# A change to a kernel

A Trainium2 kernel in raw Bass. Each change is traced through the code before it is run; then its result is given, and at the end why.

## The inputs

From the reference program:

~~~python
D_MODEL = 1024
BATCH = 1
SEQ = 512
DEPTH = 1
DEC_BATCH = 8
DEC_SEQ = 1
PAST_LEN = 4096
PAGE_SIZE = 128
D_MIX = D_MODEL
D_NSA = D_MIX // 2
D_CONV = D_MIX - D_NSA
HEAD_DIM = 64
N_HEADS = D_NSA // HEAD_DIM
N_KV = 2
GQ = N_HEADS // N_KV
CONV_W = 3
CMP_STRIDE = 16
CMP_RATIO = 2
CMP_LEN = CMP_STRIDE * CMP_RATIO
CMP_HIDDEN = 2 * HEAD_DIM
SLC_LEN = 64
N_SELECT = 16
WINDOW = 512
WIN_QBLOCK = 128
SLC_QBLOCK = 32
N_BUCKETS = 32
MAX_DISTANCE = 128
N_GROUPS = 4
N_EXP = 8
TOP_K = 2
D_FF = 256
ALPHA = (2 * DEPTH) ** 0.25
BETA = (8 * DEPTH) ** -0.25
NEG = -1e30
FORCE = 1e6
N_IN = D_NSA + 6 * N_KV * HEAD_DIM + 3 * N_HEADS + 3 * D_CONV
kernel_name = 'hymba_conv_nsa_hmoe_decode_step'
~~~

The reference program's inputs, by name, type and shape:

~~~text
x_prompt: float32 [1, 512, 1024]
x_sample: float32 [8, 1, 1024]
cache_kv: float32 [1, 320, 128, 4, 2, 64]
page_table: int32 [8, 32]
cache_win: float32 [1, 8, 512, 2, 2, 64]
state_conv: float32 [1, 8, 2, 512]
w_in: float32 [1, 1024, 2840]
conv_w: float32 [1, 3, 512]
pe_k: float32 [1, 32, 64]
pe_v: float32 [1, 32, 64]
w_ck1: float32 [1, 32, 64, 128]
w_ck2: float32 [1, 128, 64]
w_cv1: float32 [1, 32, 64, 128]
w_cv2: float32 [1, 128, 64]
g_nsa: float32 [1, 512]
g_conv: float32 [1, 512]
w_out: float32 [1, 1024, 1024]
ln1_g: float32 [1, 1024]
ln1_b: float32 [1, 1024]
w_rg: float32 [1, 1024, 4]
b_rg: float32 [1, 4]
w_re: float32 [1, 1024, 32]
b_re: float32 [1, 32]
w_eg: float32 [1, 4, 8, 1024, 256]
w_eu: float32 [1, 4, 8, 1024, 256]
w_ed: float32 [1, 4, 8, 256, 1024]
ln2_g: float32 [1, 1024]
ln2_b: float32 [1, 1024]
rel_bias: float32 [32, 8]
~~~

## The kernel

This version passes the check below. Parts that the changes do not touch are left out, as marked.

~~~python
from contextlib import ExitStack
import math
import numpy as np
import concourse.bass as bass
from concourse import mybir
F32 = mybir.dt.float32
I32 = mybir.dt.int32
U32 = mybir.dt.uint32
ACT = mybir.ActivationFunctionType
ALU = mybir.AluOpType
AX = mybir.AxisListType.X
ds = bass.ds
# ... lines 13 to 18 left out
QT = SEQ // P
TT = QT + 1
HD, NKV, GQ = 64, 2, 4
NH = NKV * GQ
# ... lines 23 to 38 left out
EX = NG * NE
# ... lines 40 to 48 left out
CAP = 96
PASSES = -(-TOK // CAP)
SLOTS = PASSES * EX
# ... lines 52 to 66 left out
def constants():
# ... lines 68 to 77 left out
    c["sel_b"] = (k == 2 * b + g // GQ).reshape(16, -1)
# ... lines 79 to 92 left out
    c["slot_iota"] = np.tile(np.arange(SLOTS), (P, 1))
# ... lines 94 to 103 left out
class Own:
    def __init__(self, engine, sem):
        self.engine, self.sem, self.n, self.turn = engine, sem, 0, None
# ... lines 107 to 109 left out
    def settle(self):
        self.engine.wait_ge(self.sem, self.n if self.turn is None else self.turn + self.n)
    def enter(self, turn, per):
        self.turn, self.start, self.per = turn * per, self.n, per
    def leave(self, turns):
        assert self.n - self.start == self.per, (self.n - self.start, self.per)
        self.turn, self.n = None, self.start + turns * self.per
# ... lines 117 to 121 left out
def project(nc, ctx, io, psum, long, mid):
    def sb(name, shape, dt=F32):
        return ctx.enter_context(nc.sbuf_tensor(name, shape, dt))
    def sem(name):
        return ctx.enter_context(nc.semaphore(name))
# ... lines 127 to 145 left out
    pg_i = sb("pg_i", [16, 16], I32)
# ... lines 147 to 162 left out
    mt_cc, mt_cb = sem("mt_cc"), sem("mt_cb")
# ... lines 164 to 177 left out
    def _(sp):
# ... lines 179 to 181 left out
        for c in range(2):
            for g in range(NKV):
                for i in range(2):
                    col = g * GQ * HD + (2 * c + i) * HD
# ... lines 186 to 192 left out
        with sp.Fori(0, CT // 2) as pair:
            ct = pair * 2
            for s in range(2):
                sp.wait_ge(mtile, ct * 3 + 8 + 3 * s)
                for n, part in enumerate((2, 1, 0)):
                    sp.dma_start(wring[:, s, :, n * P:(n + 1) * P],
                                 w_in[:, :, ds(ct * P + O_CONV + part * DG + s * P, P)]
# ... lines 200 to 215 left out
    def _(act):
        act.dma_start(long.consts[:, :], io.c0).then_inc(consts_loaded, 16)
# ... lines 218 to 259 left out
                    act.copy(mid.xTp[par * HD:(par + 1) * HD, 2 * i + g, :, :], src).then_inc(relaid, 1)
        act.wait_ge(relaid, 8)
        with act.Fori(0, CT) as ct:
# ... lines 263 to 269 stand in the diff
        pe.wait_ge(consts_loaded, 32)
        pe.wait_ge(x_loaded, 16 * TT)
        for t in range(TT):
# ... lines 273 to 288 left out
        def small_transposes():
            pe.wait_ge(small_loaded, 16 * 8)
            for ct in range(CT):
                pe.transpose(psum[:, 6, 16 * ct:16 * ct + 16], rows_in[0:16, ct * P:(ct + 1) * P], ident[0:16, 0:16])
                pe.transpose(psum[:, 6, 64 + 3 * ct:67 + 3 * ct], small_in[0:3, ct * P:(ct + 1) * P], ident[0:3, 0:3])
# ... lines 294 to 351 left out
        with pe.Fori(0, CT // 2) as pair:
            ct = pair * 2
            for s in range(2):
                pe.wait_ge(w_loaded[s], ct * 24 + 16 * (5 + 3))
                for n, bank in enumerate((4, 0, 2)):
# ... lines 357 to 365 stand in the diff
        for ct in range(CT):
            last = pe.transpose(psum[0:10, 6, ct * P:(ct + 1) * P], ukeep[:, ct, :], ident)
        last.then_inc(misc_made, 1)
    @block.vector
    def _(dve):
# ... lines 371 to 418 left out
        for g in range(NKV):
            rows = slice(g * HD, (g + 1) * HD)
            own.did(dve.tensor_copy(long.q8[rows, :, g * GQ:(g + 1) * GQ],
# ... lines 422 to 428 left out
        own.did(dve.tensor_copy(long.kT[:, 0, :], kvT[:, 2, :]))
        own.did(dve.tensor_copy(long.kT[:, 1, :], kvT[:, 4, :]))
        dve.wait_ge(relaid, 8)
# ... lines 432 to 447 stand in the diff
            own.did(dve.tensor_scalar(acc[:, SEQ:TOK], u[:, 2 + SEQ:], taps[2], None, ALU.mult))
            own.settle()
            own.did(dve.scalar_tensor_tensor(acc[:, 0:SEQ], u[:, 1:1 + SEQ], taps[1], acc[:, 0:SEQ], ALU.mult, ALU.add))
# ... lines 451 to 454 left out
            dve.tensor_copy(ukeep[:, ds(ct, 1), :], u[:, SEQ:SEQ + 10].unsqueeze(1)).then_inc(u_made, 1)
            dve.wait_ge(u_made, ct + 1)
            dve.wait_ge(mtile, ct * 3 + 14)
            own.settle()
            z = long.zT[:, ds(ct, 1), :].rearrange("p a n -> p (a n)")
            own.did(dve.tensor_tensor(z[:, 0:HALF], psum[:, 2, 0:HALF], acc[:, 0:HALF], ALU.mult))
            dve.tensor_tensor(z[:, HALF:TOK], psum[:, 3, 0:HALF], acc[:, HALF:TOK], ALU.mult).then_inc(mt_cb, 1)
# ... lines 462 to 469 left out
def compress(nc, ctx, io, psum, long, mid):
    def sb(name, shape, dt=F32):
        return ctx.enter_context(nc.sbuf_tensor(name, shape, dt))
    def sem(name):
        return ctx.enter_context(nc.semaphore(name))
# ... lines 475 to 493 left out
    c_made, c_act, c_dve = sem("c_made"), sem("c_act"), sem("c_dve")
    h_made, h_act = sem("h_made"), sem("h_act")
    o_made, o_dve = sem("o_made"), sem("o_dve")
    b_made, b_dve = sem("b_made"), sem("b_dve")
# ... lines 498 to 505 left out
    USES = 7
# ... lines 507 to 515 left out
    PLAN = schedule()
    TICKET = {use: n for n, use in enumerate(use for s in range(9) for use in PLAN[s])}
    SOFT = {use[:2]: n for n, use in enumerate(sorted(
        (use for use in TICKET if use[2] == (0 if use[0] == "c" else 1)), key=TICKET.get))}
    @block.sync
    def _(sp):
# ... lines 522 to 526 left out
        def window(b, u, landed):
            sp.dma_start(wraw[:, u, :, :].rearrange("p t c -> p (t c)"),
                         io.cache_win[ds(b, 1)].rearrange("b (p t) c -> (b p) (t c)", t=4)
                         ).then_inc(win_loaded[u], 16)
            sp.wait_ge(win_loaded[u], landed)
            sp.dma_start(wraw[0:1, u, 0, :], io.fresh[ds(b, 1), 4 * KVW:]).then_inc(win_new[u], 16)
        for u in range(2):
            window(u, u, 16)
# ... lines 535 to 541 stand in the diff
        with pool.Fori(0, DB // 2 - 1) as pair:
            b = pair * 2
            for u in range(2):
# ... lines 545 to 548 left out
    def _(pe):
# ... lines 550 to 556 left out
        def transposes(b, unit, fills):
            u, n = unit // 2, unit % 2
            if n == 0 and 0 in fills:
                for h in range(2):
# ... lines 561 to 567 stand in the diff
                                            mid.raw[:, 2 * u + h, 2 * f + j, n * KVW:(n + 1) * KVW], ident)
# ... lines 569 to 576 stand in the diff
                                     cT[:, unit % 2, g, j, r:r + NCMP], start=r + j == 0, stop=r + j == JP)
            last.then_inc(h_made, 1)
        def output(b, s):
# ... lines 580 to 586 stand in the diff
            else:
                for h in range(2):
                    m = P if h == 0 else NCMP - P
                    last = pe.matmul(psum[0:m, 6, h * KVW + g * HD:h * KVW + (g + 1) * HD],
                                     hid[:, s % 2, h * P:h * P + m], w2[:, 1, :], start=True, stop=True)
            if g == 1:
# ... lines 593 to 599 stand in the diff
                pe.wait_ge(win_new[u], b * 8 + 16)
                for n in range(4):
                    last = pe.transpose(psum[:, 7, n * P:(n + 1) * P], wraw[:, u, n, 0:KVW], ident)
            elif (kind, i) == ("w", 1):
# ... lines 604 to 610 stand in the diff
                for n in range(4 if kind == "w" else 2):
                    m = NCMP - P if kind == "c" and n == 1 else P
                    last = pe.matmul(psum[0:m, 7, n * NH:(n + 1) * NH], sc[:, x, n * P:n * P + m],
                                     ident[0:NH, 0:NH], start=True, stop=True)
            elif kind == "w":
                for g in range(NKV):
                    for n in range(4):
                        last = pe.matmul(psum[0:HD, 7, g * GQ:(g + 1) * GQ],
# ... lines 619 to 625 stand in the diff
                        last = pe.matmul(psum[0:HD, 7, g * GQ:(g + 1) * GQ], vc[0:m, n, g * HD:(g + 1) * HD],
                                         pT[0:m, 0, n * NH + g * GQ:n * NH + (g + 1) * GQ], start=n == 0, stop=n == 1)
            last.then_inc(b_made, 1)
        with pe.Fori(0, DB // 2) as pair:
            b = pair * 2
            transposes(b, 0, range(JP))
            for s in range(8):
# ... lines 633 to 637 left out
                for kind, u, i in PLAN[s]:
                    use(b, kind, u, i)
            output(b, 7)
            for kind, u, i in PLAN[8]:
                use(b, kind, u, i)
# ... lines 643 to 654 left out
        last.then_inc(o_made, 1)
    @block.scalar
    def _(act):
        act.wait_ge(bias_read, 1)
        def rows_in(b, unit, fills):
            for f in fills:
                act.wait_ge(c_made, b * 16 + 8 * unit + f + 1)
                for g in range(NKV):
                    for j in range(2):
# ... lines 664 to 669 stand in the diff
            for s in range(8):
                if s < 6:
                    rows_in(b, s // 2 + 1, range(4 * (s % 2) + 1, 4 * (s % 2) + 4, 2))
# ... lines 673 to 676 left out
                for kind, u, i in PLAN[s] + (PLAN[8] if s == 7 else []):
                    if (kind, i) in (("c", 0), ("w", 1)):
                        x = 0 if kind == "c" else 1
                        m = NCMP if kind == "c" else WIN
                        act.wait_ge(neg_max, b * 2 + SOFT[kind, u] + 1)
# ... lines 682 to 692 left out
    def _(dve):
# ... lines 694 to 696 left out
        def rows_in(b, unit, fills):
            for f in fills:
                dve.wait_ge(c_made, b * 16 + 8 * unit + f + 1)
                for g in range(NKV):
                    for j in range(2):
                        last = dve.tensor_copy(cT[j * HD:(j + 1) * HD, unit % 2, g, f, :],
                                               psum[g * HD:(g + 1) * HD, f % 4, j * CHUNKS:(j + 1) * CHUNKS])
                last.then_inc(c_dve, 1)
        def output(b, s):
            u, n, g = s // 4, s % 4 // 2, s % 2
            if g == 1:
                dve.wait_ge(o_made, b * 2 + 2 * u + n + 1)
                if n == 0:
                    dve.tensor_copy(kc[:, 0:NCMP], psum[:, 6, 0:NCMP]).then_inc(o_dve, 1)
                else:
                    own.did(dve.tensor_copy(vc[:, 0, :], psum[:, 6, 0:KVW]))
                    dve.tensor_copy(vc[0:NCMP - P, 1, :], psum[0:NCMP - P, 6, KVW:2 * KVW]).then_inc(o_dve, 1)
        def use(b, kind, u, i):
            dve.wait_ge(b_made, b * USES + TICKET[kind, u, i] + 1)
            x = 0 if kind == "c" else 1
            if (kind, i) == ("w", 0):
                dve.tensor_copy(kwT[:, :], psum[:, 7, :]).then_inc(b_dve, 1)
            elif (kind, i) in (("c", 0), ("w", 1)):
                m = NCMP if kind == "c" else WIN
# ... lines 721 to 727 stand in the diff
                own.settle()
                dve.tensor_scalar(sc[:, x, 0:m], ex[:, x, 0:m], st[:, x, 2:3], None, ALU.mult).then_inc(prob_made, 1)
            elif (kind, i) == ("w", 2):
                dve.tensor_copy(pT[:, 1, 0:4 * NH], psum[:, 7, 0:4 * NH]).then_inc(b_dve, 1)
# ... lines 732 to 738 stand in the diff
                    own.did(dve.tensor_reduce(long.pgT[0:m, n, ds(b * 2 + 2 * u, 2)],
                                              pT[0:m, 0, n * NH:(n + 1) * NH].rearrange("p (g r) -> p g r", g=NKV),
# ... lines 741 to 746 stand in the diff
            rows_in(b, 0, range(0, JP, 2))
            for u in range(2):
                dve.tensor_copy(q8[:, u, :], long.q8[:, ds(b + u, 1), :].rearrange("p a h -> p (a h)")
                                ).then_inc(q_staged, 1)
            for s in range(8):
# ... lines 752 to 755 left out
                for kind, u, i in PLAN[s]:
                    use(b, kind, u, i)
            output(b, 7)
            for kind, u, i in PLAN[8]:
                use(b, kind, u, i)
        own.leave(DB // 2)
        dve.wait_ge(o_made, 2 * DB + 1)
        own.did(dve.tensor_copy(long.kcp[:, :], psum[:, 6, 0:PCMP]))
        own.did(dve.tensor_copy(long.vcp[:, :], psum[0:PCMP, 6, P:2 * P]))
def select(nc, ctx, io, psum, long):
    def sb(name, shape, dt=F32):
        return ctx.enter_context(nc.sbuf_tensor(name, shape, dt))
    def sem(name):
        return ctx.enter_context(nc.semaphore(name))
    R = DB * NKV
# ... lines 771 to 774 left out
    blk_i = sb("blk_i", [R, 16], I32)
    page_i = sb("page_i", [R, 16], I32)
# ... lines 777 to 782 left out
    tab_i = sb("tab_i", [DB, PAGES], I32)
# ... lines 784 to 862 left out
def attend(nc, ctx, io, psum, long):
    def sb(name, shape, dt=F32):
        return ctx.enter_context(nc.sbuf_tensor(name, shape, dt))
    def sem(name):
        return ctx.enter_context(nc.semaphore(name))
    ITEMS = NKV * QT
    RING = 4
# ... lines 870 to 879 left out
    sel_stage = sb("sel_stage", [P, RING, NKV * 8], I32)
    apart = sb("apart_d", [P, 1])
# ... lines 882 to 891 left out
    t_made, t_act, t_dve = sem("t_made"), sem("t_act"), sem("t_dve")
    o_made, o_read = sem("o_made_d"), sem("o_read_d")
    gathered = [sem(f"sel_gathered{s}") for s in range(RING)]
    fresh_in = [sem(f"sel_fresh{s}") for s in range(RING)]
    staged = sem("sel_staged")
    k_made, k_act, k_dve = sem("k_made"), sem("k_act"), sem("k_dve")
    q_staged = sem("sel_q")
    y_made, y_biased, y_max, y_exp, y_prob = sem("y_made"), sem("y_biased"), sem("y_max"), sem("y_exp"), sem("y_prob")
    p_made, p_read = sem("p_made"), sem("p_read")
    v_made, v_read = sem("v_made"), sem("v_read")
# ... lines 902 to 907 left out
    def _(sp):
        hankel = bass.AP(io.vhan.tensor, 0, [[1, P], [HCOLS, NH], [1, HW]])
        sp.dma_start(skew[:, :, :], hankel).then_inc(skew_loaded, 16)
        for b in range(RING):
# ... lines 912 to 918 stand in the diff
    @block.gpsimd
# ... lines 920 to 926 stand in the diff
                pool.tensor_tensor(apart[:, 0:1], long.consts[:, 0:1], long.consts[:, 1:2], ALU.add)
                for g in range(NKV):
                    for j in range(8):
                        m = P if j < 7 else SLC
                        pool.indirect_dma_start(
                            sel[0:m, s, g, j, :], None, io.cache_rows,
                            bass.IndirectOffsetOnAxis(ap=sel_stage[0:m, s, g * 8 + j:g * 8 + j + 1], axis=0)
# ... lines 934 to 939 stand in the diff
            for x in range(2):
                pe.matmul(psum[:, 2 * (n % 2) + x, 0:w], qs[rows, t * P:(t + 1) * P], long.kT[rows, x, 0:w],
# ... lines 942 to 944 left out
        def transposes(r, n):
            g, t, w = item(n)
            pe.wait_ge(s_exp, r * ITEMS + n + 1)
            pe.wait_ge(c_biased, r * ITEMS + min(n + 2, ITEMS))
# ... lines 949 to 951 left out
                    last = pe.transpose(psum[:, 5 + x, k * P:(k + 1) * P], pr[:, n % 2, x, k * P:(k + 1) * P], ident)
            last.then_inc(t_made, 1)
# ... lines 954 to 961 stand in the diff
                    pe.matmul(psum[:, 7, x * HD:(x + 1) * HD], prT[:, n % 2, x, k * P:(k + 1) * P],
                              long.kvtok[:, k, col:col + HD], start=k == 0, stop=k == t)
            pe.matmul(psum[:, 7, 2 * HD:3 * HD], pcT[:, n % 2, :], long.vcp[:, g * HD:(g + 1) * HD],
# ... lines 965 to 978 stand in the diff
            pe.wait_ge(gathered[s % RING], 256 * (b // RING + 1))
            pe.wait_ge(fresh_in[s % RING], 32 * (b // RING + 1))
# ... lines 981 to 990 left out
        def sample_scores(b):
# ... lines 992 to 997 left out
            pe.matmul(psum[0:NH, 5, 0:SELK - 512], q8[:, b % 2, :], ksT[:, b % 2, 512:SELK],
                      start=True, stop=True).then_inc(y_made, 1)
        def sample_values(b):
# ... lines 1001 to 1010 left out
            for g in range(NKV):
                for j in range(8):
                    m = P if j < 7 else SLC + 1
                    last = pe.matmul(psum[0:HD, 7, g * GQ:(g + 1) * GQ],
# ... lines 1015 to 1021 stand in the diff
                sample_scores(b)
            if b:
# ... lines 1024 to 1030 left out
    def _(act):
        def exps(r, n):
            g, t, w = item(n)
            act.wait_ge(s_max, r * ITEMS + n + 1)
# ... lines 1035 to 1038 left out
                           bias=st[:, n % 4, 2, 0:1], accum_out=st[:, n % 4, 2, 1:2]).then_inc(s_exp, 1)
        def rows_in(r, n):
            g, t, w = item(n)
# ... lines 1042 to 1048 stand in the diff
                rows_in(r, n)
                if n + 1 < ITEMS:
                    exps(r, n + 1)
# ... lines 1052 to 1057 left out
                act.wait_ge(y_max, b + 1)
                act.activation(sc[:, b % 2, 0:SELK], sc[:, b % 2, 0:SELK], ACT.Exp, bias=ss[:, b % 2, 0:1],
                               accum_out=ss[:, b % 2, 1:2]).then_inc(y_exp, 1)
# ... lines 1061 to 1066 stand in the diff
            s, k = r * ITEMS + n, n % 4
            dve.wait_ge(s_made, s + 1)
            dve.tensor_tensor(pc[:, n % 2, 0:PCMP], psum[:, 4, 0:PCMP], bc[:, g, t, :], ALU.add).then_inc(c_biased, 1)
# ... lines 1070 to 1080 left out
        def rows_in(r, n):
            g, t, w = item(n)
            dve.wait_ge(t_made, r * ITEMS + n + 1)
            own.did(dve.tensor_copy(pcT[:, n % 2, :], psum[0:PCMP, 4, P:2 * P]))
            dve.tensor_copy(prT[:, n % 2, 1, 0:w], psum[:, 6, 0:w]).then_inc(t_dve, 1)
        def merge(r, n):
            g, t, w = item(n)
            s, k = r * ITEMS + n, n % 4
# ... lines 1089 to 1092 left out
            own.settle()
            col = r * 3 + g * GQ * 3
            own.did(dve.tensor_tensor(st[:, k, 0:2, 2:3], st[:, k, 0:2, 3:4],
# ... lines 1096 to 1102 stand in the diff
            own.did(dve.scalar_tensor_tensor(out, psum[:, 7, HD:2 * HD], st[:, k, 1, 2:3], out, ALU.mult, ALU.add))
            own.settle()
            dve.scalar_tensor_tensor(out, psum[:, 7, 2 * HD:3 * HD], st[:, k, 2, 2:3], out,
# ... lines 1106 to 1112 stand in the diff
                for t in range(QT):
                    first = 480 + P * t
                    own.did(dve.tensor_copy(bc[:, g, t, ::-1], head[:, first - 16 * (PCMP - 1):first + 1:16]))
# ... lines 1116 to 1118 left out
            for n in range(ITEMS):
                rows_in(r, n)
                if n + 2 < ITEMS:
                    biases(r, n + 2)
                merge(r, n)
        own.leave(GQ)
        for b in range(DB + 1):
            if b < DB:
# ... lines 1127 to 1131 left out
                dve.wait_ge(y_made, b + 1)
# ... lines 1133 to 1150 left out
                dve.tensor_scalar(s[:, 0:SELK], s[:, 0:SELK], ss[:, b % 2, 2:3], None, ALU.mult).then_inc(y_prob, 1)
            if b:
                dve.wait_ge(p_made, b)
# ... lines 1154 to 1160 stand in the diff
        gates = long.gates[0:DB, QT, :].rearrange("p (h x) -> p h x", x=3)
        tmp = qs[0:DB, :].rearrange("p (h d) -> p h d", d=HD)
        for x, gate in enumerate((0, 2, 1)):
# ... lines 1164 to 1169 left out
def mix(nc, ctx, io, psum, long):
    def sb(name, shape, dt=F32):
        return ctx.enter_context(nc.sbuf_tensor(name + "_mix", shape, dt))
    def sem(name):
        return ctx.enter_context(nc.semaphore(name + "_mix"))
# ... lines 1175 to 1205 left out
    over = sb("over", [P, TT * 2, PASSES - 1])
    hot_pos = sb("hot_pos", [P, TT * 2, CAP])
    hot_slot = sb("hot_slot", [P, TT * 2, SLOTS])
# ... lines 1209 to 1212 left out
    found = sb("found", [CAP, SLOTS])
    empty = sb("empty", [CAP, SLOTS])
    first = sb("first", [CAP, SLOTS])
    choice = sb("choice", [CAP, SLOTS], I32)
    count = sb("count", [1, EX + PASSES + 2])
    ident = long.c0("ident")
    consts = sb("consts", [P, io.cE.shape[1]])
    def c_e(name):
        at, full = io.where[name]
        return consts[:, at:at + full.shape[1]]
# ... lines 1223 to 1254 left out
    def _(pool):
        def everywhere(row):
            return bass.AP(row.tensor, row.offset, [[0, P], [1, row.shape[1]]])
        pool.dma_start(consts[:, :], io.cE).then_inc(small_in, 16)
# ... lines 1259 to 1269 left out
    def _(pe):
        def turn(t):
# ... lines 1272 to 1325 left out
        turn(0)
# ... lines 1327 to 1338 left out
        for t in range(1, TT):
            turn(t)
# ... lines 1341 to 1351 left out
        for t in range(TT):
            for k in range(2):
                n = 2 * t + k
                last = pe.matmul(psum[0:CAP, 5, 0:SLOTS], hot_pos[0:rows(t), n, :], hot_slot[0:rows(t), n, :],
# ... lines 1356 to 1387 left out
    def _(dve):
# ... lines 1389 to 1497 left out
        own.did(dve.tensor_scalar(steps[:, :], iota[:, 1:PASSES], float(CAP), None, ALU.mult))
# ... lines 1499 to 1503 left out
        own.did(dve.scalar_tensor_tensor(pos, pass_, -float(CAP), rank_, ALU.mult, ALU.add))
# ... lines 1505 to 1512 left out
        dve.tensor_tensor(hot_pos[:, :, :], iota[:, 0:CAP].unsqueeze(1).to_broadcast([P, 2 * TT, CAP]),
                          pos.unsqueeze(2).to_broadcast([P, 2 * TT, CAP]), ALU.is_equal).then_inc(slot_hot, 1)
# ... lines 1515 to 1523 left out
        then(dve.tensor_copy(found[:, :], psum[0:CAP, 5, 0:SLOTS]))
        own.did(dve.tensor_scalar(empty[:, :], found[:, :], 0.0, c_e("spare")[0:CAP, :], ALU.is_equal, ALU.mult))
# ... lines 1526 to 1529 left out
        own.did(dve.tensor_scalar(long.table[:, 0:SLOTS], choice[:, :], 1, None, ALU.logical_shift_right))
        own.did(dve.memset(long.table[:, SLOTS:], 0))
# ... lines 1532 to 1538 left out
def experts(nc, io, psum, long):
    with ExitStack() as ctx:
        def sb(name, shape, dt=F32):
            return ctx.enter_context(nc.sbuf_tensor(name + "_exp", shape, dt))
        def sem(name):
            return ctx.enter_context(nc.semaphore(name + "_exp"))
        RING = 4
        TURNS = EX // RING
# ... lines 1547 to 1550 left out
        x = sb("x", [CAP, RING, D])
        stage = sb("stage", [CAP, RING], I32)
        to = sb("to", [CAP, RING], I32)
        apart = sb("apart", [P, 2 + RING])
        xT = sb("xT", [P, KT, CAP])
        sg = sb("sg", [P, FT * CAP])
        gs = sb("gs", [P, FT * CAP])
        hT = sb("hT", [P, FT, CAP])
        y = sb("y", [CAP, RING, D])
        ident = long.c0("ident")[0:CAP, 0:CAP]
        half = KT // 2 * CAP
        w_in = [sem(f"w_in{s}") for s in range(RING)]
        x_in = [sem(f"x_in{s}") for s in range(RING)]
        staged, to_staged = sem("staged"), sem("to_staged")
        t_made = [sem(f"t_made{s}") for s in range(RING)]
        xt_act, xt_dve = sem("xt_act"), sem("xt_dve")
# ... lines 1567 to 1572 stand in the diff
        def _(sp):
            passes = sp.value_load(long.passes[0:1, 0:1], min_val=1, max_val=PASSES)
# ... lines 1575 to 1581 stand in the diff
                        sp.dma_start(wu[:, s, :, :], io.w_eu[ds(e, 1), :, :].rearrange("a (p k) f -> p (a k) f", k=KT)
                                     ).then_inc(w_in[s], 16)
                        sp.dma_start(wd[:, s, :, :], io.w_ed[ds(e, 1), :, :].rearrange("a (p j) n -> p (a j) n", j=FT)
                                     ).then_inc(w_in[s], 16)
        @block.gpsimd
        def _(pool):
            turns = pool.value_load(long.passes[0:1, 1:2], min_val=TURNS, max_val=PASSES * TURNS)
            def fetch(s):
# ... lines 1590 to 1616 stand in the diff
            def turned(s, fills, before):
                pe.wait_ge(x_in[s], fills * 16)
                pe.wait_ge(xt_act, before)
                pe.wait_ge(xt_dve, before)
                for k in range(KT):
# ... lines 1622 to 1627 stand in the diff
                                 start=True, stop=True)
            last.then_inc(t_made[0], 1)
            with pe.Fori(0, turns) as turn:
                for s in range(RING):
                    n = turn * RING + s
                    pe.wait_ge(xt_act, n + 1)
                    pe.wait_ge(xt_dve, n + 1)
                    pe.wait_ge(w_in[s], (turn + 1) * 48)
                    for bank, w in ((2, wg), (3, wu)):
                        for j in range(FT):
                            for k in range(KT):
                                last = pe.matmul(psum[:, bank, j * CAP:(j + 1) * CAP], w[:, s, k, j::FT], xT[:, k, :],
                                                 start=k == 0, stop=k == KT - 1)
# ... lines 1641 to 1648 stand in the diff
                                             start=j == 0, stop=j == FT - 1)
                    last.then_inc(y_made[s], 1)
        @block.scalar
        def _(act):
# ... lines 1653 to 1669 stand in the diff
            turns = dve.value_load(long.passes[0:1, 1:2], min_val=TURNS, max_val=PASSES * TURNS)
# ... lines 1671 to 1677 stand in the diff
                    n = turn * RING + s
                    dve.wait_ge(sg_made, n + 1)
                    dve.tensor_tensor(gs[:, :], psum[:, 2, 0:FT * CAP], sg[:, :], ALU.mult).then_inc(gs_made, 1)
# ... lines 1681 to 1690 stand in the diff
        def sb(name, shape, dt=F32):
            return ctx.enter_context(nc.sbuf_tensor(name + "_fin", shape, dt))
        def sem(name):
            return ctx.enter_context(nc.semaphore(name + "_fin"))
# ... lines 1695 to 1766 left out
def rest(nc, whole, attention, io, psum, long, upto):
    def sb(stack, name, shape, dt=F32):
        return stack.enter_context(nc.sbuf_tensor(name, shape, dt))
    with attention:
        long.otok = sb(attention, "otok", [P, TT, DG])
        long.sel_idx = sb(attention, "sel_idx", [P, DB * NKV, 8], I32)
        long.flag62 = sb(attention, "flag62", [NH, DB, 16])
        with ExitStack() as stage:
            select(nc, stage, io, psum, long)
        if upto > 3:
            with ExitStack() as stage:
                attend(nc, stage, io, psum, long)
        if upto > 4:
            with ExitStack() as stage:
                mix(nc, stage, io, psum, long)
# ... lines 1782 to 1791 left out
def hybrid_layer(nc, io, upto):
    with ExitStack() as whole:
        def sb(stack, name, shape, dt=F32):
            return stack.enter_context(nc.sbuf_tensor(name, shape, dt))
        psum = whole.enter_context(nc.psum_tensor("psum", [P, 8, 512], F32))
        long, mid = Store(), Store()
        long.consts = sb(whole, "consts", [P, io.c0.shape[1]])
# ... lines 1799 to 1805 stand in the diff
        def c0(name, rows=P):
            at, full = io.where[name]
            return long.consts[0:rows, at:at + full.shape[1]]
        long.c0 = c0
        with ExitStack() as attention:
            long.qT = sb(attention, "qT", [P, GQ, TOK])
# ... lines 1812 to 1820 left out
            with ExitStack() as cache:
                mid.raw = sb(cache, "raw", [P, 4, STRIDE, 2 * KVW])
                mid.stage = sb(cache, "stage", [P, 4, STRIDE], I32)
                mid.idx = sb(cache, "idx", [P, 16, STRIDE], I32)
                mid.apart = sb(cache, "apart", [P, 1])
# ... lines 1826 to 1829 left out
                mid.gathered = [cache.enter_context(nc.semaphore(f"gathered{s}")) for s in range(4)]
                mid.staged = cache.enter_context(nc.semaphore("staged"))
                def gather(pool, slot, half, fill):
                    pool.tensor_copy(mid.stage[:, slot, :], mid.idx[:, ds(half, 1), :].rearrange(
                        "p a j -> p (a j)")).then_inc(mid.staged, 1)
                    pool.wait_ge(mid.staged, fill + 1)
                    pool.tensor_tensor(mid.apart[:, 0:1], long.consts[:, 0:1], long.consts[:, 1:2], ALU.add)
                    for j in range(STRIDE):
                        pool.indirect_dma_start(mid.raw[:, slot, j, :], None, io.cache_rows,
                                                bass.IndirectOffsetOnAxis(ap=mid.stage[:, slot, j:j + 1], axis=0)
                                                ).then_inc(mid.gathered[slot], 16)
                mid.gather = gather
                with ExitStack() as stage:
                    project(nc, stage, io, psum, long, mid)
                if upto > 1:
                    with ExitStack() as stage:
                        compress(nc, stage, io, psum, long, mid)
            if upto > 2:
                rest(nc, whole, attention, io, psum, long, upto)
# ... lines 1849 to 1852 left out
def declare(nc, inputs, upto=99):
    io = Store()
    arrays = {}
    def give(name, a):
        arrays[f"in_{name}_dram"] = a
        return nc.dram_tensor(f"in_{name}_dram", a.shape, mybir.dt.from_np(a.dtype), kind="ExternalInput").ap()
    table = constants()
    def together(group, names):
        at = 0
        for n in names:
            table[n] = (at, table[n][1])
            at += table[n][1].shape[1]
        return give(group, np.concatenate([table[n][1] for n in names], axis=1))
    io.c0 = together("c0", [n for n in table if n not in A_ONLY + C_ONLY + E_ONLY])
# ... lines 1867 to 1869 left out
    io.where = table
# ... lines 1871 to 1895 left out
    out = {name: nc.dram_tensor(f"out_{name}_dram", shape, F32, kind="ExternalOutput").ap() for shape, name in _OUTS}
# ... lines 1897 to 1904 left out
    def scratch(name, shape, dt=F32):
        return nc.dram_tensor(name, shape, dt, kind="Internal").ap()
# ... lines 1907 to 1909 left out
    io.yrows = scratch("expert_rows", (2 * TOK + CAP, D))
# ... lines 1911 to 1919 left out
~~~

## The check

Each version is built for the chip and then run in the instruction-level simulator with its race detector on. The run must end, and the outputs must be finite and agree with the reference within bounds. A version can fail by a data race, a semaphore race, a deadlock, NaN or inf, wrong values, a read of memory that it has not written, or a refusal by the build. The simulator fills memory that was never written with NaN and refuses most reads of bytes that still belong to an earlier tile.

## Change 1, to the kernel above

~~~diff
--- before.py
+++ after.py
@@ -263,7 +263,7 @@
             for h in range(2):
                 if h == 0:
                     act.wait_ge(mtile, ct * 3 + 12)
-                    act.wait_ge(mt_cc, ct * 1)
+                    act.wait_ge(mt_cc, ct * 1 + 1)
                 act.copy(chT[:, h * HALF:(h + 1) * HALF], psum[:, 4 + h, 0:HALF]).then_inc(mt_act, 1)
     @block.tensor
     def _(pe):
@@ -357,9 +357,9 @@
                     if n == 0:
                         pe.wait_ge(mt_act, ct * 2 + 12 + 2 * s)
                     elif n == 1:
-                        pe.wait_ge(mt_cc, ct + s)
+                        pe.wait_ge(mt_cc, ct + s + 1)
                     else:
-                        pe.wait_ge(mt_cb, ct + s)
+                        pe.wait_ge(mt_cb, ct + s + 1)
                     tile(bank, lambda k: wring[:, s, k, n * P:(n + 1) * P], P)
         pe.wait_ge(u_made, CT)
         pe.wait_ge(kvt_act, TT)
@@ -432,16 +432,18 @@
         dve.wait_ge(mtile, 12)
         own.settle()
         own.did(dve.memset(u[:, 0:2], 0.0))
+        dve.sem_inc(mt_cc, 1)
+        dve.sem_inc(mt_cb, 1)
         with dve.Fori(0, CT) as ct:
             own.enter(ct, 8)
             dve.wait_ge(mt_act, ct * 2 + 14)
             dve.wait_ge(mtile, ct * 3 + 13)
             own.settle()
-            dve.wait_ge(mt_cb, ct)
+            dve.wait_ge(mt_cb, ct + 1)
             own.did(dve.tensor_tensor(u[:, 2:2 + HALF], psum[:, 0, 0:HALF], chT[:, 0:HALF], ALU.mult))
             dve.tensor_tensor(u[:, 2 + HALF:], psum[:, 1, 0:HALF], chT[:, HALF:TOK], ALU.mult).then_inc(mt_cc, 1)
             own.settle()
-            dve.wait_ge(mt_cc, ct + 1)
+            dve.wait_ge(mt_cc, ct + 2)
             taps = [coef[:, ds(ct * 3 + 64 + j, 1)] for j in range(3)]
             old = [coef[:, ds(ct * 16 + j, 16 - j)][:, ::2] for j in range(2)]
             own.did(dve.tensor_scalar(acc[:, 0:SEQ], u[:, 2:2 + SEQ], taps[2], None, ALU.mult))
@@ -535,7 +537,7 @@
         with sp.Fori(0, DB // 2 - 1) as pair:
             b = pair * 2
             for u in range(2):
-                sp.wait_ge(b_dve, b * USES + TICKET["w", u, 3] + 1)
+                sp.wait_ge(b_dve, b * USES + TICKET["w", u, 3] + 2)
                 window(b + 2 + u, u, b * 8 + 32)
     @block.gpsimd
     def _(pool):
@@ -561,7 +563,7 @@
                     pe.wait_ge(gathered[2 * u + h], b * 128 + 256)
             for f in fills:
                 done = b * 8 + 4 * unit + f // 2
-                pe.wait_ge(c_act if f % 2 else c_dve, done if unit == 0 and f < 2 else done - 1)
+                pe.wait_ge(c_act if f % 2 else c_dve, (done if unit == 0 and f < 2 else done - 1) + 1)
                 for j in range(2):
                     for h in range(2):
                         last = pe.transpose(psum[:, f % 4, j * CHUNKS + h * P:j * CHUNKS + (h + 1) * P],
@@ -569,8 +571,8 @@
                 last.then_inc(c_made, 1)
         def hidden(b, s):
             unit, n, g = s // 2, s % 4 // 2, s % 2
-            pe.wait_ge(c_dve, b * 8 + 4 * unit + 4)
-            pe.wait_ge(c_act, b * 8 + 4 * unit + 4)
+            pe.wait_ge(c_dve, b * 8 + 4 * unit + 5)
+            pe.wait_ge(c_act, b * 8 + 4 * unit + 5)
             for r in range(2):
                 for j in range(JP):
                     last = pe.matmul(psum[:, 4 + s % 2, 0:NCMP], w1[:, n, r * JP + j, :],
@@ -580,7 +582,7 @@
             u, n, g = s // 4, s % 4 // 2, s % 2
             pe.wait_ge(h_act, b * 4 + s + 1)
             if g == 0:
-                pe.wait_ge(o_dve, b * 2 + 2 * u + n)
+                pe.wait_ge(o_dve, b * 2 + 2 * u + n + 1)
             if n == 0:
                 last = pe.matmul(psum[g * HD:(g + 1) * HD, 6, 0:NCMP], w2[:, 0, :], hid[:, s % 2, 0:NCMP],
                                  start=True, stop=True)
@@ -593,7 +595,7 @@
                 last.then_inc(o_made, 1)
         def use(b, kind, u, i):
             t = b * USES + TICKET[kind, u, i]
-            pe.wait_ge(b_dve, t)
+            pe.wait_ge(b_dve, t + 1)
             x = 0 if kind == "c" else 1
             if kind == "w" and i == 0:
                 pe.wait_ge(win_loaded[u], b * 8 + 16)
@@ -604,7 +606,7 @@
                 pe.wait_ge(q_staged, b + u + 1)
                 last = pe.matmul(psum[0:NH, 7, :], q8[:, u, :], kwT[:, :], start=True, stop=True)
             elif (kind, i) == ("c", 0):
-                pe.wait_ge(o_dve, b * 2 + 2 * u + 1)
+                pe.wait_ge(o_dve, b * 2 + 2 * u + 2)
                 last = pe.matmul(psum[0:NH, 7, 0:NCMP], q8[:, u, :], kc[:, 0:NCMP], start=True, stop=True)
             elif (kind, i) in (("w", 2), ("c", 1)):
                 pe.wait_ge(prob_made, b * 2 + SOFT[kind, u] + 1)
@@ -619,7 +621,7 @@
                                          wraw[:, u, n, KVW + g * HD:KVW + (g + 1) * HD],
                                          pT[:, 1, n * NH + g * GQ:n * NH + (g + 1) * GQ], start=n == 0, stop=n == 3)
             else:
-                pe.wait_ge(o_dve, b * 2 + 2 * u + 2)
+                pe.wait_ge(o_dve, b * 2 + 2 * u + 3)
                 for g in range(NKV):
                     for n in range(2):
                         m = P if n == 0 else NCMP - P
@@ -664,6 +666,7 @@
                         last = act.copy(cT[j * HD:(j + 1) * HD, unit % 2, g, f, :],
                                         psum[g * HD:(g + 1) * HD, f % 4, j * CHUNKS:(j + 1) * CHUNKS])
                 last.then_inc(c_act, 1)
+        act.sem_inc(c_act, 1)
         with act.Fori(0, DB // 2) as pair:
             b = pair * 2
             rows_in(b, 0, range(1, JP, 2))
@@ -721,7 +724,7 @@
                 bias = long.b_cs[:, 0:NCMP] if kind == "c" else long.b_win[:, :]
                 n = b * 2 + SOFT[kind, u] + 1
                 dve.tensor_tensor(sc[:, x, 0:m], psum[0:NH, 7, 0:m], bias, ALU.add).then_inc(b_dve, 1)
-                dve.wait_ge(b_dve, b * USES + TICKET[kind, u, i] + 1)
+                dve.wait_ge(b_dve, b * USES + TICKET[kind, u, i] + 2)
                 dve.tensor_reduce(st[:, x, 0:1], sc[:, x, 0:m], AX, ALU.max, negate=True).then_inc(neg_max, 1)
                 dve.wait_ge(exp_made, n)
                 own.did(dve.reciprocal(st[:, x, 2:3], st[:, x, 1:2]))
@@ -732,7 +735,7 @@
             elif (kind, i) == ("c", 1):
                 own.did(dve.tensor_copy(pT[:, 0, 0:NH], psum[:, 7, 0:NH]))
                 dve.tensor_copy(pT[0:NCMP - P, 0, NH:2 * NH], psum[0:NCMP - P, 7, NH:2 * NH]).then_inc(b_dve, 1)
-                dve.wait_ge(b_dve, b * USES + TICKET[kind, u, i] + 1)
+                dve.wait_ge(b_dve, b * USES + TICKET[kind, u, i] + 2)
                 own.settle()
                 for n in range(2):
                     m = P if n == 0 else NCMP - P
@@ -741,6 +744,9 @@
                                               AX, ALU.add))
             else:
                 dve.tensor_copy(long.oT[:, x, ds(b * 8 + 8 * u, 8)], psum[0:HD, 7, 0:NH]).then_inc(b_dve, 1)
+        dve.sem_inc(c_dve, 1)
+        dve.sem_inc(o_dve, 1)
+        dve.sem_inc(b_dve, 1)
         with dve.Fori(0, DB // 2) as pair:
             b = pair * 2
             own.enter(pair, 12)
@@ -912,7 +918,7 @@
             for g in range(NKV):
                 sp.dma_start(sel[SLC:SLC + 1, b, g, 7, :], io.fresh[b:b + 1, 2 * KVW:4 * KVW]).then_inc(fresh_in[b], 16)
         for b in range(RING, DB):
-            sp.wait_ge(v_made, b - RING + 1)
+            sp.wait_ge(v_made, b - RING + 2)
             for g in range(NKV):
                 sp.dma_start(sel[SLC:SLC + 1, b - RING, g, 7, :], io.fresh[b:b + 1, 2 * KVW:4 * KVW]
                              ).then_inc(fresh_in[b - RING], 16)
@@ -920,7 +926,7 @@
     def _(pool):
         with pool.Fori(0, DB // RING) as four:
             for s in range(RING):
-                pool.wait_ge(v_made, four * (s + 1))
+                pool.wait_ge(v_made, four * (s + 1) + 1)
                 pool.tensor_copy(sel_stage[:, s, :], long.sel_idx[:, ds(four * 2 * RING + 2 * s, 2), :].rearrange(
                     "p r j -> p (r j)")).then_inc(staged, 1)
                 pool.wait_ge(staged, four * RING + s + 1)
@@ -934,6 +940,8 @@
                         ).then_inc(gathered[s], 16)
     @block.tensor
     def _(pe):
+        pe.sem_inc(v_made, 1)
+        pe.sem_inc(o_made, 1)
         def scores(r, n):
             g, t, w = item(n)
             rows = slice(g * HD, (g + 1) * HD)
@@ -954,8 +962,8 @@
         def values(r, n):
             g, t, w = item(n)
             pe.wait_ge(t_act, r * ITEMS + n + 1)
-            pe.wait_ge(t_dve, r * ITEMS + n + 1)
-            pe.wait_ge(o_read, r * ITEMS + n)
+            pe.wait_ge(t_dve, r * ITEMS + n + 2)
+            pe.wait_ge(o_read, r * ITEMS + n + 1)
             for x in range(2):
                 col = (3 + 2 * x) * KVW + g * HD
                 for k in range(t + 1):
@@ -965,14 +973,14 @@
                       start=True, stop=True).then_inc(o_made, 1)
         with pe.Fori(0, GQ) as r:
             pe.wait_ge(staged_q, r + 1)
-            pe.wait_ge(t_dve, r * ITEMS)
+            pe.wait_ge(t_dve, r * ITEMS + 1)
             scores(r, 0)
             pe.wait_ge(c_biased, r * ITEMS + 1)
             scores(r, 1)
             for n in range(ITEMS):
                 transposes(r, n)
                 if n + 2 < ITEMS:
-                    pe.wait_ge(t_dve, r * ITEMS + n + 1)
+                    pe.wait_ge(t_dve, r * ITEMS + n + 2)
                     scores(r, n + 2)
                 values(r, n)
         def keys(b, s):
@@ -1015,7 +1023,7 @@
                                      sel[0:m, b % RING, g, j, KVW + g * HD:KVW + (g + 1) * HD],
                                      pT[0:m, b % 2, j * NH + g * GQ:j * NH + (g + 1) * GQ], start=j == 0, stop=j == 7)
             last.then_inc(v_made, 1)
-        pe.wait_ge(o_read, GQ * ITEMS)
+        pe.wait_ge(o_read, GQ * ITEMS + 1)
         for b in range(DB + 1):
             if b < DB:
                 keys(b, b)
@@ -1042,7 +1050,7 @@
             act.wait_ge(t_made, r * ITEMS + n + 1)
             act.copy(prT[:, n % 2, 0, 0:w], psum[:, 5, 0:w]).then_inc(t_act, 1)
         with act.Fori(0, GQ) as r:
-            act.wait_ge(o_made, r * ITEMS)
+            act.wait_ge(o_made, r * ITEMS + 1)
             act.copy(qs[:, :], long.qT[:, ds(r, 1), 0:SEQ].rearrange("p a n -> p (a n)")).then_inc(staged_q, 1)
             exps(r, 0)
             for n in range(ITEMS):
@@ -1061,6 +1069,8 @@
     @block.vector
     def _(dve):
         own = Own(dve, own_dve)
+        dve.sem_inc(o_read, 1)
+        dve.sem_inc(t_dve, 1)
         dve.wait_ge(skew_loaded, 16)
         def biases(r, n):
             g, t, w = item(n)
@@ -1096,7 +1106,7 @@
                                       long.gates[:, t, ds(col + 1, 2)].unsqueeze(2), ALU.mult))
             own.did(dve.tensor_tensor(st[:, k, 2, 2:3], st[:, k, 2, 3:4], long.gates[:, t, ds(col, 1)], ALU.mult))
             own.settle()
-            dve.wait_ge(o_made, s + 1)
+            dve.wait_ge(o_made, s + 2)
             out = long.otok[:, t, ds(r * HD + g * GQ * HD, HD)]
             own.did(dve.tensor_scalar(out, psum[:, 7, 0:HD], st[:, k, 0, 2:3], None, ALU.mult))
             own.settle()
@@ -1106,7 +1116,7 @@
                                      ALU.mult, ALU.add).then_inc(o_read, 1)
         with dve.Fori(0, GQ) as r:
             own.enter(r, NKV * (1 + QT) + ITEMS * (2 + 3 + 1 + 4 + 2))
-            dve.wait_ge(o_read, r * ITEMS)
+            dve.wait_ge(o_read, r * ITEMS + 1)
             for g in range(NKV):
                 head = skew[:, ds(r + g * GQ, 1), :].rearrange("p a y -> p (a y)")
                 own.did(dve.tensor_copy(bs[:, g, ::-1], head[:, 384:640]))
@@ -1154,7 +1164,7 @@
                 c = b - 1
                 own.did(dve.tensor_copy(pT[:, c % 2, 0:7 * NH], psum[:, 6, 0:7 * NH]))
                 dve.tensor_copy(pT[0:SLC + 1, c % 2, 7 * NH:], psum[0:SLC + 1, 6, 7 * NH:8 * NH]).then_inc(p_read, 1)
-                dve.wait_ge(v_made, b)
+                dve.wait_ge(v_made, b + 1)
                 dve.tensor_copy(long.oT[:, 2, c * NH:(c + 1) * NH], psum[0:HD, 7, 0:NH]).then_inc(v_read, 1)
         dve.wait_ge(g_made, 1)
         out = long.otok[0:DB, QT, :].rearrange("p (h d) -> p h d", d=HD)
@@ -1567,6 +1577,7 @@
         gu_made, sg_made, gs_made, h_made = sem("gu_made"), sem("sg_made"), sem("gs_made"), sem("h_made")
         y_made = [sem(f"y_made{s}") for s in range(RING)]
         y_act, y_dve = sem("y_act"), sem("y_dve")
+        y_free = sem("y_free")
         y_out = [sem(f"y_out{s}") for s in range(RING)]
         block = ctx.enter_context(nc.Block())
         @block.sync
@@ -1575,7 +1586,7 @@
             with sp.Fori(0, passes) as p:
                 with sp.Fori(0, TURNS) as turn:
                     for s in range(RING):
-                        sp.wait_ge(y_made[s], p * TURNS + turn)
+                        sp.wait_ge(y_made[s], p * TURNS + turn + 1)
                         e = turn * RING + s
                         sp.dma_start(wg[:, s, :, :], io.w_eg[ds(e, 1), :, :].rearrange("a (p k) f -> p (a k) f", k=KT)
                                      ).then_inc(w_in[s], 16)
@@ -1590,27 +1601,31 @@
                 pool.indirect_dma_start(x[:, s, :], None, io.x1,
                                         bass.IndirectOffsetOnAxis(ap=stage[:, s:s + 1], axis=0)).then_inc(x_in[s], 16)
             pool.tensor_copy(stage[:, 0:1], long.table[:, 0:1]).then_inc(staged, 1)
-            pool.wait_ge(staged, 1)
+            pool.tensor_copy(stage[:, 1:2], long.table[:, 1:2]).then_inc(staged, 1)
+            pool.sem_inc(y_free, 1)
+            pool.wait_ge(staged, 2)
             fetch(0)
+            fetch(1)
             with pool.Fori(0, turns) as turn:
                 for u in range(RING):
-                    s = (u + 1) % RING
-                    pool.wait_ge(t_made[s], turn + (u + 1) // RING)
-                    pool.tensor_copy(stage[:, s:s + 1], long.table[:, ds(turn * RING + u + 1, 1)]).then_inc(staged, 1)
-                    pool.wait_ge(staged, turn * RING + u + 2)
+                    s = (u + 2) % RING
+                    pool.wait_ge(t_made[s], turn + (u + 2) // RING + 1)
+                    pool.tensor_copy(stage[:, s:s + 1], long.table[:, ds(turn * RING + u + 2, 1)]).then_inc(staged, 1)
+                    pool.wait_ge(staged, turn * RING + u + 3)
                     pool.tensor_tensor(apart[:, 0:1], long.consts[:, 0:1], long.consts[:, 1:2], ALU.add)
                     fetch(s)
                     n = turn * RING + u
                     pool.tensor_copy(to[:, u:u + 1], long.dest[:, ds(n, 1)]).then_inc(to_staged, 1)
                     pool.wait_ge(to_staged, n + 1)
-                    pool.wait_ge(y_act, n + 1)
-                    pool.wait_ge(y_dve, n + 1)
+                    if u:
+                        pool.wait_ge(y_out[u - 1], turn * 16 + 16)
+                    pool.wait_ge(y_act, n + 2)
+                    pool.wait_ge(y_dve, n + 2)
                     pool.tensor_tensor(apart[:, 1:2], long.consts[:, 0:1], long.consts[:, 1:2], ALU.add)
                     pool.indirect_dma_start(io.yrows, bass.IndirectOffsetOnAxis(ap=to[:, u:u + 1], axis=0),
                                             y[:, u, :], None).then_inc(y_out[u], 16)
-            for s in range(RING):
-                pool.wait_ge(y_out[s], turns * 16)
-                pool.tensor_tensor(apart[:, s + 2:s + 3], long.consts[:, 0:1], long.consts[:, 1:2], ALU.add)
+                pool.wait_ge(y_out[RING - 1], turn * 16 + 16)
+                pool.tensor_tensor(apart[:, 2:3], long.consts[:, 0:1], long.consts[:, 1:2], ALU.add).then_inc(y_free, 1)
         @block.tensor
         def _(pe):
             turns = pe.value_load(long.passes[0:1, 1:2], min_val=TURNS, max_val=PASSES * TURNS)
@@ -1622,6 +1637,9 @@
                     bank, col = k // 4, (k % 4) * CAP
                     last = pe.matmul(psum[:, bank, col:col + CAP], x[:, s, k::KT], ident, start=True, stop=True)
                 last.then_inc(t_made[s], 1)
+            for s in range(RING):
+                pe.sem_inc(y_made[s], 1)
+                pe.sem_inc(t_made[s], 1)
             pe.wait_ge(x_in[0], 16)
             for k in range(KT):
                 last = pe.matmul(psum[:, k // 4, (k % 4) * CAP:(k % 4 + 1) * CAP], x[:, 0, k::KT], ident,
@@ -1641,8 +1659,8 @@
                     last.then_inc(gu_made, 1)
                     turned((s + 1) % RING, turn + 1 + (s + 1) // RING, n + 1)
                     pe.wait_ge(h_made, n + 1)
-                    pe.wait_ge(y_act, n)
-                    pe.wait_ge(y_dve, n)
+                    pe.wait_ge(y_act, n + 1)
+                    pe.wait_ge(y_dve, n + 1)
                     for i in range(2):
                         for j in range(FT):
                             last = pe.matmul(psum[0:CAP, 6 + i, :], hT[:, j, :], wd[:, s, j, i * 512:(i + 1) * 512],
@@ -1653,17 +1671,18 @@
             turns = act.value_load(long.passes[0:1, 1:2], min_val=TURNS, max_val=PASSES * TURNS)
             def rows_in():
                 act.copy(xT[:, 0:KT // 2, :].rearrange("p k n -> p (k n)"), psum[:, 0, 0:half]).then_inc(xt_act, 1)
-            act.wait_ge(t_made[0], 1)
+            act.sem_inc(y_act, 1)
+            act.wait_ge(t_made[0], 2)
             rows_in()
             with act.Fori(0, turns) as turn:
                 for s in range(RING):
                     n = turn * RING + s
                     act.wait_ge(gu_made, n + 1)
                     act.activation(sg[:, :], psum[:, 2, 0:FT * CAP], ACT.Sigmoid).then_inc(sg_made, 1)
-                    act.wait_ge(t_made[(s + 1) % RING], turn + 1 + (s + 1) // RING)
+                    act.wait_ge(t_made[(s + 1) % RING], turn + 1 + (s + 1) // RING + 1)
                     rows_in()
-                    act.wait_ge(y_made[s], turn + 1)
-                    act.wait_ge(y_out[s], turn * 16)
+                    act.wait_ge(y_made[s], turn + 2)
+                    act.wait_ge(y_free, turn + 1)
                     act.copy(y[:, s, 0:512], psum[0:CAP, 6, :]).then_inc(y_act, 1)
         @block.vector
         def _(dve):
@@ -1671,7 +1690,8 @@
             def rows_in():
                 dve.tensor_copy(xT[:, KT // 2:KT, :].rearrange("p k n -> p (k n)"), psum[:, 1, 0:half]
                                 ).then_inc(xt_dve, 1)
-            dve.wait_ge(t_made[0], 1)
+            dve.sem_inc(y_dve, 1)
+            dve.wait_ge(t_made[0], 2)
             rows_in()
             with dve.Fori(0, turns) as turn:
                 for s in range(RING):
@@ -1681,10 +1701,10 @@
                     dve.wait_ge(gs_made, n + 1)
                     dve.tensor_tensor(hT[:, :, :].rearrange("p j n -> p (j n)"), gs[:, :], psum[:, 3, 0:FT * CAP],
                                       ALU.mult).then_inc(h_made, 1)
-                    dve.wait_ge(t_made[(s + 1) % RING], turn + 1 + (s + 1) // RING)
+                    dve.wait_ge(t_made[(s + 1) % RING], turn + 1 + (s + 1) // RING + 1)
                     rows_in()
-                    dve.wait_ge(y_made[s], turn + 1)
-                    dve.wait_ge(y_out[s], turn * 16)
+                    dve.wait_ge(y_made[s], turn + 2)
+                    dve.wait_ge(y_free, turn + 1)
                     dve.tensor_copy(y[:, s, 512:1024], psum[0:CAP, 7, :]).then_inc(y_dve, 1)
 def finish(nc, io, psum, long):
     with ExitStack() as ctx:
@@ -1799,7 +1819,7 @@
         long.zT = sb(whole, "zT", [P, CT, TOK])
         long.gains = sb(whole, "gains", [P, 2 * CT])
         long.gates = sb(whole, "gates", [P, TT, GATES])
-        long.table = sb(whole, "table", [CAP, SLOTS + 1], I32)
+        long.table = sb(whole, "table", [CAP, SLOTS + 2], I32)
         long.dest = sb(whole, "dest", [CAP, SLOTS], I32)
         long.weights = sb(whole, "weights", [P, TT, 2])
         long.passes = sb(whole, "passes", [1, 2], I32)
~~~

### Trace

1. The hunks, in order.
- 263, 357, 432 (project): `mt_cc` and `mt_cb` each get one `dve.sem_inc`; their waits on ACT, PE and DVE rise by 1.
- 535 to 741 (compress): `c_act`, `c_dve`, `o_dve`, `b_dve` get one `sem_inc`; waits on SP, PE and DVE rise by 1. PSUM banks 0 to 7.
- 912 to 1154 (attend): the same for `v_made`, `o_made` (PE) and `o_read`, `t_dve` (DVE).
- 1567: new semaphore `y_free`.
- 1575: SP's `y_made[s]` wait rises by 1.
- 1590 (Pool): gathers run two items ahead; `stage`, `x`, `staged`, `x_in`, `t_made`; `y_out` waits move into the loop; the tail loop is removed.
- 1622, 1641: PE pre-increments `y_made`, `t_made`; `y_act` and `y_dve` waits rise by 1.
- 1653 to 1681: ACT and DVE pre-increment `y_act`, `y_dve`; the `y_out[s]` wait becomes `y_free`.
- 1799: `long.table` widens to `SLOTS + 2`.

2. project. Does each shifted wait still name the same event? At ct=0 ACT waits `mt_cc >= 1`, met by the `sem_inc`. The first `then_inc(mt_cc)` follows `mt_act >= 14`, which needs ACT's copies, so it cannot arrive earlier. DVE's `mt_cc >= ct + 2` is 2 at ct=0: the pre-increment plus its own multiply. PE's `ct + s + 1` is the old value plus one. The `sem_inc` sits before the DVE loop, behind the waits on `relaid` and `mtile >= 12`, which do not depend on `mt_cc`. No cycle forms.

3. compress. At b=0, unit 0: f=0,1 give done=0 and wait 1; f=2,3 give done=1 and wait 1. The pre-increments meet all four. At f=4, done=2 and the wait is 2: one real copy, of f=0 out of bank 0, the bank f=4 rewrites. `hidden` waits 5 at unit 0, four real copies. `o_dve` and `b_dve` are +1 in all printed places, including the two self-waits and SP's window wait. Lines 545 to 548 and 643 to 654 are left out; any wait there on these semaphores cannot be checked.

4. attend. Pool: four=0 waits 1; four=1 waits s+2, that is s+1 real `v_made`, freeing `sel` slot s. SP at b=4 waits 2, one real. `values` at r=0, n=0 waits `t_dve >= 2` and `o_read >= 1`. `merge` waits `o_made >= s + 2`. The final `o_read` wait is 4·8+1=33, and 32 merges plus the pre-increment reach 33. Lines 949 to 951, 981 to 990, 992 to 997 and 1001 to 1010 are left out.

5. The `sem_inc` instructions. None carries data; each stands before every counted `then_inc` of its semaphore on the same engine. The Trainium skill ("PSUM — Partial Sum Buffer") warns that a sequencer-side increment is no completion signal. Here no wait of value 1 guards data from the same stage, so the warning does not bite.

6. experts, table bounds. PASSES = ceil(520/96) = 6 if TOK is 512+8, so SLOTS = 192 and turns ≤ 48. The largest column is 47·4+3+2 = 193 = SLOTS+1, inside the 194 columns. `dve.memset(long.table[:, SLOTS:], 0)` writes both spare columns. Growth is 4 bytes a partition.

7. experts, the `x` ring. Pool trip n fetches item n+2 into slot (u+2)%4.
- n=0: slot 2, `t_made[2] >= 1`, met by the pre-increment.
- n=2: slot 0, `t_made[0] >= 2`, item 0 transposed by the prologue.
- n=3: slot 1, `t_made[1] >= 2`, item 1 transposed in PE trip 0.
- n=9 (turn 2, u=1): slot 3, `>= 3`, items 3 and 7 done; item 11 goes in.
Each transposition followed `x_in[s]`, so the earlier gather is finished with `stage[:, s]` too. `staged` is 2 after the prologue and n+3 after trip n, matching the wait. PE's `x_in` waits are unchanged and count fills per slot correctly, with one gather in flight per slot.

8. experts, the `y` ring. At turn t ACT and DVE wait `y_free >= t + 1`, t real increments. The increment ending turn t-1 follows `y_out[0..2]` (waited at u=1..3) and `y_out[3]`, each at 16t. All four slots are then drained before a rewrite. Is there a cycle? Pool's turn t needs `y_act >= 4t+5`, item 4t+3, which needs only `y_free >= t + 1`. PE trip n needs the gather of item n+1, issued in Pool trip n-1, after the scatter of n-2. Each round of this chain leads back to a lower Pool trip. The removed tail waited all `y_out[s]` at turns·16; the last turn's in-loop waits reach the same values, followed by the `apart[:, 2:3]` instruction.

9. experts, the last trips. With T turns the last Pool trips are n=4T-2 and n=4T-1, fetching items 4T (slot 0) and 4T+1 (slot 1). Who waits for them? PE's last `turned((s + 1) % RING, turn + 1 + (s + 1) // RING, ...)` at s=3 waits `x_in[0] >= 16(T+1)`, covering item 4T. For slot 1 the highest wait is at s=0 of the last turn: `x_in[1] >= 16T`. Slot 1 now receives T+1 gathers: the prologue's `fetch(1)` and one at u=3 of every turn. `x_in[1]` therefore ends at 16(T+1), and no printed line waits past 16T. In the passing code the last gather was item 4T, which PE waited for. The new version leaves one indirect DMA into `x[:, 1, :]`, with its 16 increments, unwaited when the `ExitStack` releases `x` and `x_in[1]`.

10. Does the later scatter cover it? Pool issues the u=3 scatter after that gather and waits `y_out[3]`. The Trainium skill ("DMA: Bandwidth & Descriptors") states that an engine's semaphore write lands after its earlier writes and that all 16 engines post on the software path. That could cover the gather on the chip. The same text warns that a shared queue is no substitute for waiting on the first DMA's own semaphore. By that rule neither the write into `x` nor the increments on `x_in[1]` are ordered with what follows. `finish` opens new semaphores and buffers straight after; its body, lines 1695 to 1766, is left out. What a block's end waits for, the Trainium skill does not say.

11. Weighing. The +1 shifts agree in every printed place, and the rings of steps 7 and 8 close without a cycle. The one open fault is the gather of item 4T+1, present on every schedule and for any number of passes. Its increments on `x_in[1]` have no wait before the semaphore is released, which is met first, at the end of `experts`. A data race on `x[:, 1, :]` comes later and only if a `finish` buffer lands on those bytes. The version would pass if the `y_out[3]` wait is counted as covering the earlier gather. The forecast is a semaphore race on `x_in[1]`.

Verdict before the run: it fails with a semaphore race (chance of passing: 40 in 100).

### Result

The version passed the check.

## Why change 1 passed

A near version failed with a data race:

~~~text
RaceCondition: Single-core race (core 0)
WRITE(expert_rows) without proper synchronization with prior op WRITE(expert_rows) that updates y_out0_exp to 16, but this WRITE only waited on y_out0_exp >= 0 since its last clear or decrement (5 increments before that are not counted). Both are SDMA packets (numbered per (queue, engine) ring, over the whole run, in the order their producers registered them): prior is packet #398 on SWDGE queue 0 (qPoolDynamic) engine 11; current is packet #400 on SWDGE queue 0 (qPoolDynamic) engine 11: same ring (engine 11), but no packet from #398 up to (not including) #400 carries DMB or WB, and a bit on t [cut]
[cut]
~~~

From that version to this one:

~~~diff
--- before.py
+++ after.py
@@ -1618,4 +1618,6 @@
                     pool.tensor_copy(to[:, u:u + 1], long.dest[:, ds(n, 1)]).then_inc(to_staged, 1)
                     pool.wait_ge(to_staged, n + 1)
+                    if u:
+                        pool.wait_ge(y_out[u - 1], turn * 16 + 16)
                     pool.wait_ge(y_act, n + 2)
                     pool.wait_ge(y_dve, n + 2)
@@ -1623,6 +1625,5 @@
                     pool.indirect_dma_start(io.yrows, bass.IndirectOffsetOnAxis(ap=to[:, u:u + 1], axis=0),
                                             y[:, u, :], None).then_inc(y_out[u], 16)
-                for s in range(RING):
-                    pool.wait_ge(y_out[s], turn * 16 + 16)
+                pool.wait_ge(y_out[RING - 1], turn * 16 + 16)
                 pool.tensor_tensor(apart[:, 2:3], long.consts[:, 0:1], long.consts[:, 1:2], ALU.add).then_inc(y_free, 1)
         @block.tensor
~~~

The weakest place is the chain of scatters into `io.yrows` (`expert_rows`). The change runs the gathers two items ahead, so no gather that item n waits for is issued after the scatter of n-1, and `y_free`, raised once per turn, does not order the scatters inside it. The lines `if u: pool.wait_ge(y_out[u - 1], turn * 16 + 16)` make each scatter wait for the previous one to land. `pool.wait_ge(y_out[RING - 1], turn * 16 + 16)` orders slot 0 of the next turn.

The near version waited on all four `y_out[s]` only at the end of a turn. Its message names a write to `expert_rows` that raises `y_out0_exp` to 16, the scatter of turn 0, u=0, and a later write that never waited for it, likely u=1. Both likely hit the spare rows, which `empty` fills from `c_e("spare")` for unused positions of any slot. The rule is from the Trainium skill, "DMA: Bandwidth & Descriptors": two DMAs on one queue and engine are not ordered without the completion semaphore. The message agrees.

The original also issued the scatters without a Pool-side `y_out` wait. There the gather of item n+1, issued after the scatter of n-1, ordered them: scatter n waits `y_act >= n + 1`, ACT copies item n only after `t_made` of item n+1, and PE raises that after waiting on `x_in`, whose increments land after each engine's earlier writes. With gathers two ahead, the gather of n+1 is issued before the scatter of n-1 and no longer covers it.

The extra gather with no wait on `x_in[1]` did not fail the check. On a chip it is not run.

The trace in hindsight. Step 9 counted correctly: `x_in[1]` ends at 16(T+1), and no printed line waits past 16T. Step 11 went wrong: "Its increments on `x_in[1]` have no wait before the semaphore is released, which is met first". It assumed that an increment without a wait on `x_in[1]` itself is a race. Step 10 held the answer and set it aside. The gather is issued before the last scatter on the same software path, all 16 engines post there, and each post lands after that engine's earlier writes. `pool.wait_ge(y_out[RING - 1], turn * 16 + 16)` therefore likely covers the gather. The warning about a shared queue concerns a DMA issued without a wait, and here a full-count wait follows.

Step 8 read the `y_out[u - 1]` waits only as guards for reusing `y`. Its own count, that the gather of n+1 is issued "after the scatter of n-2", shows the order between adjacent scatters that the two-ahead gathers gave up, and it did not draw that. No step asked whether two scatters write the same rows of `io.yrows`.

To carry over. When a change moves the completion waits of indirect scatters into one DRAM tensor, check whether two scatters can name the same rows (spare rows for empty slots) and whether each waits on the previous one's semaphore. Before calling a trailing prefetch a race, look for a later full-count wait on the same software DMA path.
